# A change to a kernel

A Trainium2 kernel in raw Bass. Each change is traced through the code before it is run; then its result is given, and at the end why.

## The inputs

From the reference program:

~~~python
D_MODEL = 1024
BATCH = 1
SEQ = 256
DEPTH = 2
DEC_BATCH = 8
DEC_SEQ = 4
PAST_LEN = 2048
PAGE_SIZE = 128
N_A_LAYERS = (DEPTH + 1) // 2
N_B_LAYERS = DEPTH // 2
N_VRES = max(N_B_LAYERS - 1, 0)
CHUNK = 128
A_WIDTH = 2 * D_MODEL
A_GROUPS = 8
A_GROUP_DIM = A_WIDTH // A_GROUPS
HEAD_DIM = 64
N_HEADS = D_MODEL // HEAD_DIM
LORA_W = 64
LORA_A = 64
LORA_V = 32
LORA_G = 160
D_FF = 2816
N_EXPERTS = 8
TOP_K = 2
RMS_EPS = 1e-6
LN_EPS = 1e-5
GN_EPS = 64e-5
kernel_name = "gmlp_chunk_rwkv7_hybrid_step"
~~~

The reference program's inputs, by name, type and shape:

~~~text
x_prompt: float32 [1, 256, 1024]
x_sample: float32 [8, 4, 1024]
state_shift: float32 [1, 8, 1024]
state_wkv: float32 [1, 8, 16, 64, 64]
norm_mix_g: float32 [2, 1024]
norm_ffn_g: float32 [2, 1024]
norm_out_g: float32 [1024]
a_w_in: float32 [1, 1024, 4096]
a_b_in: float32 [1, 4096]
a_ln_g: float32 [1, 2048]
a_ln_b: float32 [1, 2048]
a_w_s: float32 [1, 8, 128, 128]
a_b_s: float32 [1, 8, 128]
a_w_out: float32 [1, 2048, 1024]
b_mu: float32 [1, 6, 1024]
b_w_rkv: float32 [1, 3, 1024, 1024]
b_w0: float32 [1, 1024]
b_w1: float32 [1, 1024, 64]
b_w2: float32 [1, 64, 1024]
b_a0: float32 [1, 1024]
b_a1: float32 [1, 1024, 64]
b_a2: float32 [1, 64, 1024]
b_v0: float32 [0, 1024]
b_v1: float32 [0, 1024, 32]
b_v2: float32 [0, 32, 1024]
b_g1: float32 [1, 1024, 160]
b_g2: float32 [1, 160, 1024]
b_k_k: float32 [1, 1024]
b_k_a: float32 [1, 1024]
b_r_k: float32 [1, 16, 64]
b_lnx_g: float32 [1, 1024]
b_lnx_b: float32 [1, 1024]
b_w_out: float32 [1, 1024, 1024]
f_w_gate: float32 [1, 1024, 2816]
f_w_up: float32 [1, 1024, 2816]
f_w_down: float32 [1, 2816, 1024]
m_router: float32 [1, 1024, 8]
m_w_gate: float32 [1, 8, 1024, 2816]
m_w_up: float32 [1, 8, 1024, 2816]
m_w_down: float32 [1, 8, 2816, 1024]
~~~

## The kernel

This version passes the check below. Parts that the changes do not touch are left out, as marked.

~~~python
from contextlib import ExitStack
import concourse.bass as bass
from concourse import mybir
ALU = mybir.AluOpType
ACT = mybir.ActivationFunctionType
AX_X = mybir.AxisListType.X
F32 = mybir.dt.float32
F32R = mybir.dt.float32r
I32 = mybir.dt.int32
U32 = mybir.dt.uint32
P = 128
D, DC = 1024, 8
NP_, NB, NS = 256, 8, 4
SMP = NB * NS
T = NP_ + SMP
TILES = ((0, 128), (128, 128), (256, 32))
# ... lines 17 to 20 left out
LW, LG = 64, 160
E_, CAP = 8, 96
# ... lines 23 to 26 left out
SLOT = 2048
RING = 4
MRING = 8
ARENA = 49328
FRING = 3
HRING = 3
EPIECES = 33
ALL = E_ * EPIECES
def trunk_kernel(nc, a, out):
    with ExitStack() as ctx:
# ... lines 37 to 40 left out
        banks = [ctx.enter_context(nc.psum_tensor(f"bank{i}", [P, 512], F32)) for i in range(8)]
        xT = sb("xT", [P, DC, T])
        vec = sb("vec", [P, 256])
        vecrows = sb("vecrows", [P, 2, P])
        omka = sb("omka", [P, DC])
        ident = sb("ident", [P, P])
        ones = sb("ones", [P, P])
        halves = sb("halves", [P, P])
        eps = sb("eps", [P, 3])
        rt = sb("rt", [P, T])
        rinv = sb("rinv", [P, T])
        with nc.sbuf_tensor("arena", [P, ARENA], F32) as arena:
# ... lines 53 to 84 left out
        with ExitStack() as third:
            third.enter_context(nc.sbuf_tensor("skip_f", [P, 19712], F32))
            vP = third.enter_context(nc.sbuf_tensor("vP", [P, AC, T], F32))
# ... lines 88 to 95 stand in the diff
        rows2 = sb("xrow", [P, 2, D])
        xrow = rows2[0:CAP]
        xgH, xgL = [sb(name, [P, DC, 2 * CAP], F32R) for name in ("xgH", "xgL")]
        ytk_rest = sb("ytk_rest", [P, 4 * D - 4 * DC * CAP])
        emem = sb("emem", [P, 1024])
        xtk = sb("xtk", [P, 3, D])
        yS = sb("yS", [P, D])
# ... lines 103 to 105 left out
        Sx = sb("Sx", [P, 3, 2 * CAP])
        Dh = nc.dram_tensor("token_rows", (T, D), F32, kind="Internal").ap()
# ... lines 108 to 111 left out
        def tokens(off, chunks=DC):
            return view(off, chunks * T, "p (c t) -> p c t", c=chunks)
        def slot(i, pattern, parts=P, n=SLOT, off=0, **kw):
            return view(i * SLOT + off, n, pattern, parts=parts, **kw)
        B = [RING * SLOT + DC * T * k for k in range(10)]
        TOK = B[9] + DC * T
        CHN = TOK + 9 * D
# ... lines 119 to 121 left out
        col, at = {}, 0
# ... lines 123 to 126 left out
        def vcol(name, c):
            return vec[:, col[name] + c:col[name] + c + 1]
# ... lines 129 to 150 left out
        kT, vfT, aT, dT = tokens(B[6]), tokens(B[7]), tokens(B[8]), tokens(B[9])
# ... lines 152 to 166 left out
        XT = view(B[0], 2 * D, "p (i h t) -> p i h t", i=2, h=H)
        X = view(B[0] + 2048, D, "p (h t) -> p h t", h=H)
# ... lines 169 to 176 left out
        lw1 = view(CHN + 3072, T, parts=LW)
        la1 = view(CHN + 3072 + T, T)[LW:P]
# ... lines 179 to 185 left out
        router = view(CHN + 7560, 64, "p (k e) -> p k e", k=DC)
# ... lines 187 to 193 left out
        W1q = view(CHN + 4096, 512, parts=2 * SMP)
        Qs = view(CHN + 4608, 256, "p (q r t) -> p q r t", q=4, r=2)
# ... lines 196 to 202 stand in the diff
        slots_i = eview(128, CAP)
        exp_i = eview(224, E_)
# ... lines 205 to 208 left out
        logit, top, topi, topf = rt3(0), rt3(1), rt3(2, U32), rt3(3)
        oh1, gate, chosen, place, wts = rt3(4), rt3(5), rt3(6), rt3(7), rt3(8)
        most = eview(rbase + 300, 2)
        most_i = eview(rbase + 302, 1).bitcast(I32)
        tokid = eview(rbase + 304, 3)
        pk = eview(rbase + 308, 6, "p (i k) -> p i k", i=3)
        pk1, pk2, pk3 = [eview(rbase + 316 + 8 * k, 6, "p (i k) -> p i k", i=3) for k in range(3)]
        ci = eview(rbase + 340, 6, "p (i k) -> p i k", i=3).bitcast(I32)
        ixi = eview(rbase + 348, E_).bitcast(I32)
# ... lines 218 to 223 stand in the diff
        LAST = E_ - 1
        psel = eview(rbase + 368, 48, "p (i k e) -> p i k e", i=3, k=2)
        S = {}
        for name in """const pool_order vec_in x_in wsS_in vec_ready tr_ready xt_ready sq_ready
# ... lines 228 to 230 left out
            lo1_ready lo1_done lo2_ready lo2_done kvr_ready kvr_done kk_raw kk_sq kn_ready kn_root kk_chain
# ... lines 232 to 238 stand in the diff
            S[name] = sem(name)
        landed = [sem(f"landed{i}") for i in range(MRING)]
# ... lines 241 to 283 left out
        for n, (loads, _, _) in enumerate(pieces):
            sums[n % RING] += 16 * len(loads)
            arrival.append(sums[n % RING])
        dense = sums + [16, 16, 16, 0]
# ... lines 288 to 292 left out
        def norm_pe(k, sq):
            nc.tensor.wait_ge(S["sq_sum"], (DC - 2) * k)
            nc.tensor.matmul(banks[6][:, 0:T], ones[:, :], sq[:, 0, :], start=True, stop=False)
            nc.tensor.wait_ge(S["sq_ready"], DC * k)
            nc.tensor.matmul(banks[6][:, 0:T], ones[:, :], sq[:, DC - 1, :], start=False, stop=True) \
                .then_inc(S["norm_sum"], 1)
# ... lines 299 to 303 left out
                nc.gpsimd.tensor_tensor(sq[:, 0, :], sq[:, 0, :], sq[:, c, :], ALU.add).then_inc(S["sq_sum"], 1)
        def norm_square(k, sq, c):
            nc.scalar.wait_ge(S["xt_ready"], DC * k + c + 1)
            nc.scalar.activation(sq[:, c, :], xT[:, c, :], ACT.Square).then_inc(S["sq_ready"], 1)
# ... lines 308 to 311 left out
        def norm_act(k, sq):
            for c in range(DC):
                norm_square(k, sq, c)
            nc.scalar.wait_ge(S["norm_sum"], k)
            nc.scalar.activation(rt[:, :], banks[6][:, 0:T], ACT.Ln, bias=eps[:, 0:1],
                                 scale=1.0 / D).then_inc(S["rms_ready"], 1)
            nc.scalar.wait_ge(S["rms_ready"], k)
            nc.scalar.activation(rinv[:, :], rt[:, :], ACT.Exp, scale=-0.5).then_inc(S["rinv_ready"], 1)
        def norm_dve(k, gain, dst):
            nc.vector.wait_ge(S["rinv_ready"], k)
            for c in range(DC):
                nc.vector.scalar_tensor_tensor(
                    out=dst[:, c, :], in0=xT[:, c, :], scalar=vec[:, gain + c:gain + c + 1],
                    in1=rinv[:, :], op0=ALU.mult, op1=ALU.mult).then_inc(S["h_ready"], 1)
# ... lines 326 to 380 left out
        def q_wait(eng, what, k):
            name, value = q_at[what, k]
# ... lines 383 to 404 stand in the diff
        TRANSPOSE_AT = (5, 9, 13, 17, 20, 22)
        BON = (6, 7, 0, 1, 2, 3, 6, 7)
# ... lines 407 to 412 stand in the diff
            return slice(64 * h2, 64 * h2 + 64)
        def bc(ap, axis, shape):
            return ap.unsqueeze(axis).to_broadcast(shape)
# ... lines 416 to 429 left out
        def _(sp):
# ... lines 431 to 461 left out
            for st in steps:
# ... lines 463 to 468 left out
                if st[0] == "q_st":
                    p = st[1]
                    q_wait(sp, "q_so", p)
                    sp.dma_start(out["wkv_sample"][0, :, 2 * p:2 * p + 2].rearrange("b h i j -> (h i) b j"), nat[p]) \
                        .then_inc(S["q_out"], 16)
# ... lines 474 to 480 stand in the diff
                sp.wait_ge(S["e_ya"], rd * E_ + (e + 1))
                sp.wait_ge(S["e_yd"], rd * E_ + (e + 1))
                sp.dma_start(Dy[CAP * e:CAP * e + CAP, :], yS[0:CAP, :]).then_inc(S["e_yout"], 16)
            def e_round(rd):
# ... lines 485 to 497 stand in the diff
                sp.dma_start(dst, ytk[0:n, i, 0, :]).then_inc(S["y_out"], 16)
# ... lines 499 to 518 left out
        def _(pool):
            g = nc.gpsimd
            count = [0]
            def step(ins):
                count[0] += 1
                ins.then_inc(S["pool_order"], 1)
                pool.wait_ge(S["pool_order"], count[0])
# ... lines 526 to 634 left out
            for i in range(3):
                g.iota(tokid[:, i:i + 1], pattern=[[0, 1]], base=P * i, channel_multiplier=1,
# ... lines 637 to 642 stand in the diff
            pool.dma_start(outg[:, :], a["norm_out_g"].rearrange("(o n) -> o n", o=1).to_broadcast([P, D])) \
                .then_inc(S["edge_rows"], 16)
# ... lines 645 to 656 stand in the diff
                                         in_offset=bass.IndirectOffsetOnAxis(ap=ixi[0:CAP, e:e + 1], axis=0)) \
                        .then_inc(S["e_rows"], 16)
# ... lines 659 to 683 left out
        def _(act):
# ... lines 685 to 795 left out
            s_.activation(lw1, banks[0][0:LW, 0:T], ACT.Tanh).then_inc(S["lo1_done"], 1)
            s_.activation(la1, banks[0][LW:P, 0:T], ACT.Copy).then_inc(S["lo1_done"], 1)
# ... lines 798 to 812 stand in the diff
# ... lines 813 to 831 left out
            for st in steps:
# ... lines 833 to 908 left out
                elif k == "gx":
                    act.wait_ge(S["gn_root"], DC)
                    for c in range(DC):
# ... lines 912 to 932 stand in the diff
                    s_.activation(xgH[:, 4 * j:4 * j + 4, CAP * (e % 2):CAP * (e % 2) + CAP],
                                  banks[2 + j][:, 0:4 * CAP].rearrange("p (c s) -> p c s", c=4),
                                  ACT.Copy).then_inc(S["e_xga"], 1)
            def e_result(rd, e):
# ... lines 937 to 953 stand in the diff
# ... lines 954 to 1023 left out
        def _(dve):
# ... lines 1025 to 1043 left out
            v.tensor_copy(vec[:, 0:P], banks[7][:, 0:P]).then_inc(S["vec_ready"], 1)
# ... lines 1045 to 1073 left out
                v.tensor_copy(xT[:, c, :], banks[4 + c % 2][:, 0:T]).then_inc(S["xt_ready"], 1)
# ... lines 1075 to 1088 left out
                    v.tensor_copy(vec[:, P:VEC_N], banks[7][:, 0:VEC_N - P]).then_inc(S["vec_ready"], 1)
# ... lines 1090 to 1136 left out
                v.scalar_tensor_tensor(out=fxL[:, c, :], in0=xT[:, c, :], scalar=vcol("norm_ffn_g", c),
                                       in1=fxH[:, c, :].bitcast(F32), op0=ALU.mult, op1=ALU.subtract).then_inc(S["f_xl"], 1)
# ... lines 1139 to 1144 left out
                v.tensor_tensor(xT[:, c, :], banks[c % 4][:, 0:T], xT[:, c, :], ALU.add).then_inc(S["xt_ready"], 1)
# ... lines 1146 to 1152 left out
                v.tensor_tensor(xT[:, c, :], sgF[:, c % 4, :], xT[:, c, :], ALU.add).then_inc(S["xt_ready"], 1)
# ... lines 1154 to 1268 left out
            for st in steps:
# ... lines 1270 to 1345 left out
                elif k == "gate":
                    c = st[1]
                    if c + 2 < DC:
                        gn_scale(c + 2)
# ... lines 1350 to 1359 stand in the diff
                ins.then_inc(S["r_chain"], 1)
            def steps_done():
                dve.wait_ge(S["r_chain"], chain[0])
# ... lines 1363 to 1372 stand in the diff
            steps_done()
# ... lines 1374 to 1381 left out
            steps_done()
            for i, (_, n) in enumerate(TILES):
# ... lines 1384 to 1417 stand in the diff
                    o = CAP * (e % 2)
                    v.tensor_tensor(xgL[:, 4 * j:4 * j + 4, o:o + CAP],
                                    banks[2 + j][:, 0:4 * CAP].rearrange("p (c s) -> p c s", c=4),
                                    xgH[:, 4 * j:4 * j + 4, o:o + CAP].bitcast(F32), ALU.subtract).then_inc(S["e_xgd"], 1)
            def e_result(rd, e):
# ... lines 1423 to 1428 stand in the diff
                trash = (LAST if main(rd) else E_) * CAP
                v.tensor_scalar(pk1, pk, 0.0, None, ALU.is_ge).then_inc(S["c_chain"], 1)
                dve.wait_ge(S["c_chain"], base + 1)
                v.scalar_tensor_tensor(out=pk2, in0=pk, scalar=float(CAP), in1=pk1, op0=ALU.is_lt, op1=ALU.mult) \
                    .then_inc(S["c_chain"], 1)
                v.scalar_tensor_tensor(out=pk3, in0=topf[:, :, 0:2], scalar=float(CAP), in1=pk, op0=ALU.mult,
                                       op1=ALU.add).then_inc(S["c_chain"], 1)
                dve.wait_ge(S["c_chain"], base + 3)
                if main(rd):
                    v.scalar_tensor_tensor(out=pk2, in0=topf[:, :, 0:2], scalar=float(LAST), in1=pk2, op0=ALU.is_lt,
                                           op1=ALU.mult).then_inc(S["c_chain"], 1)
                    dve.wait_ge(S["c_chain"], base + 4)
                v.scalar_tensor_tensor(out=pk1, in0=pk3, scalar=-float(trash), in1=pk2, op0=ALU.add, op1=ALU.mult) \
                    .then_inc(S["c_chain"], 1)
                dve.wait_ge(S["c_chain"], base + (5 if main(rd) else 4))
                v.tensor_scalar(ci, pk1, float(trash), None, ALU.add).then_inc(S["c_idx"], 1)
# ... lines 1445 to 1478 left out
            def combine(rd):
                for i, (_, n) in enumerate(TILES):
                    for k in range(2):
                        dve.wait_ge(S["c_in"], rd * 96 + 96)
                        if k:
# ... lines 1484 to 1513 stand in the diff
                        q = MULT_AT.index(i)
# ... lines 1515 to 1541 left out
                if not main(rd):
                    e_result(rd, E_ - 1)
# ... lines 1544 to 1550 stand in the diff
# ... lines 1551 to 1580 left out
        def _(pe):
# ... lines 1582 to 1742 left out
# ... lines 1743 to 1757 stand in the diff
# ... lines 1758 to 1778 left out
            for n in range(0, 24, 2):
                w = slot(arrived(), "p (k n) -> p k n", k=DC)
                for j in range(2):
                    if n >= 20:
# ... lines 1783 to 1797 stand in the diff
# ... lines 1798 to 1818 left out
            for st in steps:
# ... lines 1820 to 2106 left out
                elif k == "wo":
# ... lines 2108 to 2114 left out
                    for c in range(4):
                        mm = t.matmul(banks[4 + c][:, 0:T], wo[c // 2][:, k_, P * (c % 2):P * (c % 2) + P], yT[:, k_, :],
# ... lines 2117 to 2122 stand in the diff
                    c = 2 * q + j
                    for k in range(DC):
# ... lines 2125 to 2164 stand in the diff
                for i, (_, rows) in enumerate(TILES):
# ... lines 2166 to 2182 stand in the diff
                    if c % 4 == 3:
                        mm.then_inc(S["e_xtr"], 1)
            def product(dst, lhs, rhs, start, stop):
                for m, (l, r) in enumerate(((0, 0), (0, 1), (1, 0))):
                    mm = t.matmul(dst, lhs[l], rhs[r], start=(start and m == 0), stop=(stop and m == 2),
                                  skip_group_check=True)
                return mm
            def e_hidden(rd, e, q):
# ... lines 2191 to 2193 left out
                for j in range(4 if q < 5 else 2):
                    mm = t.transpose(banks[6 + q % 2][:, CAP * j:CAP * j + CAP], hS[:, q % 2, P * j:P * j + P],
                                     ident[0:CAP, 0:CAP])
                mm.then_inc(S["e_htr"], 1)
# ... lines 2198 to 2204 stand in the diff
            def last_combine(hf):
# ... lines 2206 to 2220 left out
                return down(g, 1, 1)
# ... lines 2222 to 2232 stand in the diff
                    if i in UP_AT and (not main(rd) or e or i > 2):
# ... lines 2234 to 2237 left out
                    pe.wait_ge(S["e_lo"], rd * ALL + (g + 1))
# ... lines 2239 to 2245 stand in the diff
                                         [x[:, k, :] for x in w2], kk == 0, kk == DC - 1)
# ... lines 2247 to 2268 left out
                        mm.then_inc(S["last_sx"], 1)
# ... lines 2270 to 2277 stand in the diff
                with pe.Fori(0, 2) as ps:
# ... lines 2279 to 2297 left out
~~~

## The check

Each version is built for the chip and then run in the instruction-level simulator with its race detector on. The run must end, and the outputs must be finite and agree with the reference within bounds. A version can fail by a data race, a semaphore race, a deadlock, NaN or inf, wrong values, a read of memory that it has not written, or a refusal by the build. The simulator fills memory that was never written with NaN and refuses most reads of bytes that still belong to an earlier tile.

## Change 1, to the kernel above

~~~diff
--- before.py
+++ after.py
@@ -88,8 +88,6 @@
         ering = sb("ering", [P, MRING, SLOT])
         wH = sb("wH", [P, HRING, SLOT], F32R)
         wL = sb("wL", [P, HRING, SLOT], F32R)
-        with nc.sbuf_tensor("hrow", [P, 4, D], F32) as hrow:
-            hrow = hrow[:, 1:4, :]
         hH, hL = [sb(name, [P, FC, CAP], F32R) for name in ("hH", "hL")]
         with nc.sbuf_tensor("ytk", [P, 3, 2, D], F32) as ytk:
             pass
@@ -196,7 +194,6 @@
         XTq, Xq, T1q = [view(B[0] + 4352 + 512 * k, 512, "p (h t) -> p h t", parts=2 * SMP, h=H) for k in range(3)]
         SB = slice(SMP, 2 * SMP)
         wkvo = view(CHN + 1024 + 4 * T, 512, "p (c j) -> p c j", c=DC)
-        h3T = tokens(B[8])
         def eview(off, n, pattern=None, parts=P, **kw):
             return view(off, n, pattern, parts=parts, mem=emem, **kw)
         tri = eview(0, P)
@@ -218,6 +215,9 @@
         ost = eview(rbase + 356, 9, "p (k i) -> p k i", k=3)
         w7 = eview(rbase + 476, 9, "p (k i) -> p k i", k=3)
         ost2 = eview(rbase + 486, 3)
+        lnT, rinvT, first_w = eview(760, 3), eview(764, 3), eview(768, 3)
+        gainB = rows2[:, 0, :]
+        hrow = (yS[:, :], rows2[:, 1, :], ytk_rest[:, :])
         r_first = DC + 3 * 5 + 3 + 3 * 5
         SwT = view(CHN + 6848, T, parts=CAP)
         got = (rows2[:, 0, :], rows2[:, 1, :], ytk_rest)
@@ -232,7 +232,7 @@
             rk_ready rb_ready bon_ready scan_ready pc_ready tk_tr tk_act sc_ready ms_ready xt0_ready
             xt_tr x0_ready t1_ready t1_done x_ready x_done w1_ready w1_act w1_dve u_ready u_act u_dve s_ready s_scaled
             s_done y_part y_ready y_done st_out nat_in q_out gn_mean gn_yc gn_sq gn_var
-            gn_root gn_add g_ready yg_ready wo_ready r_const edge_rows r_logit r_chain r_exp r_e r_sel r_pos r_most xtk_dve
+            gn_root gn_add g_ready yg_ready wo_ready r_const edge_rows r_logit r_chain r_exp r_sel r_pos r_most x0_rows x0_high
             h_tr h_act h_dve e_sx e_ix e_it e_rows e_xtr e_xga e_xgd e_piece e_hi e_lo e_sg e_he e_htr e_hh e_hl e_ya e_yd
             e_yout hrow_out c_chain c_idx c_in c_add o_next o_std chunkv_out y_out q_pe q_act q_dve q_pool exp_ready scaled r_done rows_in
             vec2_in x_sq x_scaled last_sx""".split():
@@ -383,22 +383,26 @@
             eng.wait_ge(S[name], value)
         def x_count(i, m, f, x):
             return 18 * i + 4 * (m - 1) + (2 * f + x if m < 5 else f) + 1
+        def eslot(g):
+            return (g + RING) % MRING
+        def hslot(g):
+            return (g + 2) % HRING
         def expert_load(sp, rd, g):
             e, i = g // EPIECES, g % EPIECES
             if i < 20:
                 w = a["m_w_up" if i % 4 >= 2 else "m_w_gate"][0, e].rearrange("(k p) n -> p k n", p=P)
                 src = w[:, 4 * (i % 2):4 * (i % 2) + 4, 512 * (i // 4):512 * (i // 4) + 512]
-                dst = ering[:, g % MRING, :].rearrange("p (k n) -> p k n", k=4)
+                dst = ering[:, eslot(g), :].rearrange("p (k n) -> p k n", k=4)
             elif i < 22:
                 w = a["m_w_up" if i == 21 else "m_w_gate"][0, e].rearrange("(k p) n -> p k n", p=P)
                 src = w[:, :, 2560:FF]
-                dst = ering[:, g % MRING, :].rearrange("p (k n) -> p k n", k=DC)
+                dst = ering[:, eslot(g), :].rearrange("p (k n) -> p k n", k=DC)
             else:
                 src = a["m_w_down"][0].rearrange("e (r k p) n -> (e r) p k n", k=2, p=P)[e * 11 + (i - 22)]
-                dst = ering[:, g % MRING, :].rearrange("p (k n) -> p k n", k=2)
+                dst = ering[:, eslot(g), :].rearrange("p (k n) -> p k n", k=2)
             if not main(rd) or g >= MRING:
                 sp.wait_ge(S["e_lo"], rd * ALL + (g - MRING + 1))
-            sp.dma_start(dst, src).then_inc(landed[g % MRING], 16)
+            sp.dma_start(dst, src).then_inc(landed[eslot(g)], 16)
         SILU_AT = (2, 6, 10, 14, 18, 21)
         MULT_AT = (4, 8, 12, 16, 20, 22)
         HID_AT = (6, 10, 14, 18, 21, 23)
@@ -407,6 +411,8 @@
         GATE_AT = (0, 4, 8, 12, 16, 20)
         UP_AT = (2, 6, 10, 14, 18, 21)
         ADD_AT = (14, 17, 20, 23, 26, 29)
+        ROWS_AT = (5, 6, 7, 0, 1, 3)
+        FIRST_AT = (2, 6, 7, 5)
         def main(rd):
             return isinstance(rd, int)
         def hrows(h2):
@@ -474,7 +480,6 @@
             sp.wait_ge(S["end_rows"], 3)
             sp.dma_start(out["wkv_prompt"][0, 0].rearrange("(c h) i j -> (h i) c j", h=2), wkvo).then_inc(S["st_out"], 16)
             stream(len(pieces) - 1, len(pieces))
-            sp.wait_ge(S["wo_ready"], DC)
             sp.wait_ge(S["yg_ready"], DC)
             sp.wait_ge(S["q_out"], 16 * DC)
             def y_store(rd, e):
@@ -485,13 +490,17 @@
                 for g in range(ALL):
                     if g > EPIECES and g % EPIECES == 12:
                         y_store(rd, g // EPIECES - 1)
+                    if main(rd) and g == RING:
+                        sp.wait_ge(S["wo_ready"], DC)
+                    if main(rd) and g == 18:
+                        rows_store()
                     expert_load(sp, rd, g)
                 if not main(rd):
                     y_store(rd, E_ - 1)
-            for i, (t0, n) in enumerate(TILES):
-                sp.wait_ge(S["h_act"], i + 1)
-                sp.wait_ge(S["h_dve"], i + 1)
-                sp.dma_start(Dh[t0:t0 + n, :], hrow[0:n, i, :]).then_inc(S["hrow_out"], 16)
+            def rows_store():
+                for i, (t0, n) in enumerate(TILES):
+                    sp.wait_ge(S["h_dve"], i + 1)
+                    sp.dma_start(Dh[t0:t0 + n, :], hrow[i][0:n, :]).then_inc(S["hrow_out"], 16)
             def store(i):
                 n = TILES[i][1]
                 dst = out["y_sample"].rearrange("b t d -> (b t) d") if i == 2 else out["y_prompt"][0, P * i:P * i + P, :]
@@ -637,6 +646,10 @@
                        allow_small_or_imprecise_dtypes=True).then_inc(S["r_const"], 1)
             g.memset(pk, 0.0).then_inc(S["r_const"], 1)
             g.memset(topf, 0.0).then_inc(S["r_const"], 1)
+            pool.wait_ge(S["rows_in"], 64)
+            pool.wait_ge(S["vec_ready"], 2)
+            gain3 = vec[:, col["norm_ffn_g"] + 8:col["norm_ffn_g"] + 16]
+            g.tensor_tensor(router, router, bc(gain3, 2, [P, DC, E_]), ALU.mult).then_inc(S["r_const"], 1)
             step(g.memset(yS[0:1, :], 0.0))
             for e in (LAST, E_):
                 pool.dma_start(Dy[CAP * e:CAP * e + 1, :], yS[0:1, :]).then_inc(S["edge_rows"], 16)
@@ -645,12 +658,14 @@
             for c in range(DC):
                 pool.wait_ge(S["r_chain"], c + 1)
                 g.tensor_tensor(yT[:, c, :], yT[:, c, :], bonT[:, c, :], ALU.add).then_inc(S["gn_add"], 1)
+            q_wait(pool, "q_so", DC - 1)
+            pool.dma_start(gainB, a["norm_ffn_g"][1:2, :].to_broadcast([P, D])).then_inc(S["edge_rows"], 16)
             norm_add(3, tokens(B[9]))
-            pool.wait_ge(S["edge_rows"], 48)
+            pool.wait_ge(S["edge_rows"], 64)
             pool.wait_ge(S["hrow_out"], 48)
             def e_round(rd):
-                for e in range(E_):
-                    pool.wait_ge(S["e_it"], rd * E_ + (e + 1))
+                for e in range(0 if rd else 1, E_):
+                    pool.wait_ge(S["e_it"], rd * E_ + e)
                     if rd or e >= 2:
                         pool.wait_ge(S["e_xtr"], rd * 2 * E_ + 2 * (e - 1))
                     g.indirect_dma_start(out=xrow[:, e % 2, :], out_offset=None, in_=Dh[:, :],
@@ -798,15 +813,18 @@
             act.wait_ge(S["lo1_ready"], 2)
             s_.activation(lg1[:, 0, :], banks[2][:, 0:T], ACT.Sigmoid).then_inc(S["lo1_done"], 1)
             s_.activation(lg1[0:LG - P, 1, :], banks[3][0:LG - P, 0:T], ACT.Sigmoid).then_inc(S["lo1_done"], 1)
-            for n in range(16):
+            def decay_rate(n):
                 act.wait_ge(S["lo2_ready"], n + 1)
-                dst, name = (dT, "b_w0") if n < 8 else (aT, "b_a0")
-                s_.activation(dst[:, n % 8, :], banks[4 + n % 4][:, 0:T], ACT.Sigmoid, bias=vcol(name, n % 8)) \
+                dst, name = (aT, "b_a0") if n % 2 else (dT, "b_w0")
+                s_.activation(dst[:, n // 2, :], banks[4 + n % 4][:, 0:T], ACT.Sigmoid, bias=vcol(name, n // 2)) \
                     .then_inc(S["lo2_done"], 1)
             for n in range(16):
                 act.wait_ge(S["kvr_ready"], n + 1)
                 dst = (kT[:, n % 8, :], vfT[:, n % 8, :])[n // 8]
                 s_.activation(dst, banks[n % 4][:, 0:T], ACT.Copy).then_inc(S["kvr_done"], 1)
+                if n < 4:
+                    for m in range(4 * n, 4 * n + 4):
+                        decay_rate(m)
                 if n == 8:
                     for c in range(DC):
                         act.wait_ge(S["kk_raw"], c + 1)
@@ -912,21 +930,11 @@
                         s_.activation(rstd[:, c, :], rstd[:, c, :], ACT.Exp, scale=-0.5).then_inc(S["gn_root"], 1)
             act.wait_ge(S["q_out"], 16 * DC)
             act.wait_ge(S["st_out"], 16)
-            norm_act(3, tokens(B[9]))
-            for n in range(0, 6, 2):
-                act.wait_ge(S["h_tr"], n + 1)
-                i, q = n // 2, n % 2
-                rows = TILES[i][1]
-                s_.activation(hrow[0:rows, i, 512 * q:512 * q + 512], banks[2 + n % 4][0:rows, :], ACT.Copy) \
-                    .then_inc(S["h_act"], 1)
-            act.wait_ge(S["r_e"], 3)
-            for i, (_, n) in enumerate(TILES):
-                s_.activation(wts[0:n, i, 1:2], wts[0:n, i, 0:1], ACT.Exp).then_inc(S["r_exp"], 1)
             def e_w_high(rd, g):
-                act.wait_ge(landed[g % MRING], dense[g % MRING] + rd * (16 * ALL // MRING) + 16 * (g // MRING + 1))
+                act.wait_ge(landed[eslot(g)], dense[eslot(g)] + rd * (16 * ALL // MRING) + 16 * (g // MRING + 1))
                 if not (main(rd) and g < HRING):
                     act.wait_ge(S["e_piece"], rd * ALL + (g - HRING + 1))
-                s_.activation(wH[:, g % HRING, :], ering[:, g % MRING, :], ACT.Copy).then_inc(S["e_hi"], 1)
+                s_.activation(wH[:, hslot(g), :], ering[:, eslot(g), :], ACT.Copy).then_inc(S["e_hi"], 1)
             def e_x_high(rd, e):
                 for j in range(2):
                     act.wait_ge(S["e_xtr"], rd * 2 * E_ + (2 * e + j + 1))
@@ -937,17 +945,49 @@
                 act.wait_ge(S["e_piece"], rd * ALL + (e + 1) * EPIECES)
                 if not main(rd) or e:
                     act.wait_ge(S["e_yout"], rd * 16 * E_ + 16 * e - (0 if main(rd) else 16))
+                else:
+                    act.wait_ge(S["hrow_out"], 48)
                 s_.activation(yS[0:CAP, 0:512], banks[4][0:CAP, :], ACT.Copy).then_inc(S["e_ya"], 1)
-            for n in range(0, 6, 2):
-                act.wait_ge(S["h_tr"], 6 + n + 1)
-                i, q = n // 2, n % 2
+            sq3 = tokens(B[9])
+            for c in range(4):
+                norm_square(3, sq3, c)
+            e_w_high(0, 0)
+            norm_square(3, sq3, 4)
+            e_w_high(0, 1)
+            for c in range(5, DC):
+                norm_square(3, sq3, c)
+            act.wait_ge(S["norm_sum"], 3)
+            for rows, lo, hi in ((P, 0, 2), (SMP, 2, 3)):
+                s_.activation(lnT[0:rows, lo:hi], banks[2][0:rows, lo:hi], ACT.Ln, bias=eps[0:rows, 0:1],
+                              scale=1.0 / D).then_inc(S["rms_ready"], 1)
+            act.wait_ge(S["rms_ready"], 4)
+            for rows, lo, hi in ((P, 0, 2), (SMP, 2, 3)):
+                s_.activation(rinvT[0:rows, lo:hi], lnT[0:rows, lo:hi], ACT.Exp, scale=-0.5).then_inc(S["rinv_ready"], 1)
+            for n in range(6):
+                act.wait_ge(S["h_tr"], n + 1)
+                i, q = n % 3, n // 3
                 rows = TILES[i][1]
-                s_.activation(xtk[0:rows, i, 512 * q:512 * q + 512], banks[4 + n % 4][0:rows, :], ACT.Copy) \
+                s_.activation(xtk[0:rows, i, 512 * q:512 * q + 512], banks[ROWS_AT[n]][0:rows, :], ACT.Copy) \
                     .then_inc(S["h_act"], 1)
+            act.wait_ge(S["r_sel"], 6)
+            act.wait_ge(S["rinv_ready"], 4)
+            for i, (_, n) in enumerate(TILES):
+                s_.activation(wts[0:n, i, 1:2], wts[0:n, i, 0:1], ACT.Exp, scale=rinvT[0:n, i:i + 1]).then_inc(S["r_exp"], 1)
+            s_.preload_act_table_set("silu_and_others")
+            for c in range(DC):
+                if c % 4 == 0:
+                    act.wait_ge(S["x0_rows"], c // 4 + 1)
+                elif c % 4 == 2:
+                    act.wait_ge(S["e_xtr"], c // 4 + 1)
+                mm = s_.activation(xgH[:, c, 0:CAP], banks[FIRST_AT[c // 2]][:, CAP * (c % 2):CAP * (c % 2) + CAP], ACT.Copy,
+                                   scale=vcol("norm_ffn_g", DC + c))
+                if c % 2:
+                    mm.then_inc(S["e_xga" if c % 4 == 3 else "x0_high"], 1)
             def e_round(rd):
-                e_w_high(rd, 0)
-                e_w_high(rd, 1)
-                e_x_high(rd, 0)
+                if not main(rd):
+                    e_w_high(rd, 0)
+                    e_w_high(rd, 1)
+                    e_x_high(rd, 0)
                 for g in range(ALL):
                     e, i = g // EPIECES, g % EPIECES
                     if i == 0 and e:
@@ -1350,10 +1390,15 @@
                     dve.wait_ge(S["gn_add"], DC + c + 1)
                     dve.wait_ge(S["g_ready"], c + 1)
                     v.tensor_tensor(yT[:, c, :], banks[c % 4][:, 0:T], yT[:, c, :], ALU.mult).then_inc(S["yg_ready"], 1)
+            def e_w_low(rd, g):
+                dve.wait_ge(S["e_hi"], rd * ALL + (g + 1))
+                v.tensor_tensor(wL[:, hslot(g), :], ering[:, eslot(g), :], wH[:, hslot(g), :].bitcast(F32),
+                                ALU.subtract).then_inc(S["e_lo"], 1)
             for c in range(DC):
+                if c == 6:
+                    e_w_low(0, 0)
                 dve.wait_ge(S["wo_ready"], c + 1)
                 v.tensor_tensor(xT[:, c, :], banks[(c + 4) % 8][:, 0:T], xT[:, c, :], ALU.add).then_inc(S["xt_ready"], 1)
-            norm_dve(3, col["norm_ffn_g"] + 8, tokens(B[8]))
             chain = [DC]
             def step(ins):
                 chain[0] += 1
@@ -1363,10 +1408,10 @@
             def link(ins):
                 step(ins)
                 steps_done()
-            dve.wait_ge(S["r_const"], 9)
+            dve.wait_ge(S["r_const"], 10)
             dve.wait_ge(S["r_logit"], 1)
             for i, (_, n) in enumerate(TILES):
-                step(v.tensor_copy(logit[0:n, i, 0:8], banks[(0, 7, 1)[i]][0:n, 8 * i:8 * i + 8]))
+                step(v.tensor_copy(logit[0:n, i, 0:8], banks[4][0:n, 8 * i:8 * i + 8]))
             steps_done()
             for i, (_, n) in enumerate(TILES):
                 step(v.max(out=top[0:n, i, 0:8], in_=logit[0:n, i, 0:8]))
@@ -1384,34 +1429,34 @@
                 v.scalar_tensor_tensor(out=chosen[0:n, i, 0:8], in0=exp_i[0:n, :], scalar=topf[0:n, i, 1:2],
                                        in1=oh1[0:n, i, 0:8], op0=ALU.is_equal, op1=ALU.add).then_inc(S["r_sel"], 1)
             for i, (_, n) in enumerate(TILES):
-                v.tensor_tensor(wts[0:n, i, 0:1], top[0:n, i, 1:2], top[0:n, i, 0:1], ALU.subtract).then_inc(S["r_e"], 1)
-            for n in range(1, 6, 2):
-                dve.wait_ge(S["h_tr"], n + 1)
-                i, q = n // 2, n % 2
-                rows = TILES[i][1]
-                v.tensor_copy(hrow[0:rows, i, 512 * q:512 * q + 512], banks[2 + n % 4][0:rows, :]).then_inc(S["h_dve"], 1)
+                v.tensor_tensor(wts[0:n, i, 0:1], top[0:n, i, 1:2], top[0:n, i, 0:1], ALU.subtract).then_inc(S["r_sel"], 1)
+            dve.wait_ge(S["rinv_ready"], 4)
+            dve.wait_ge(S["r_sel"], 3)
+            for i, (_, n) in enumerate(TILES):
+                v.tensor_tensor(first_w[0:n, i:i + 1], chosen[0:n, i, 0:1], rinvT[0:n, i:i + 1], ALU.mult).then_inc(S["r_sel"], 1)
             dve.wait_ge(S["r_pos"], 1)
             for i, (_, n) in enumerate(TILES):
-                link(v.tensor_copy(place[0:n, i, 0:8], banks[1][0:n, 32 + 8 * i:40 + 8 * i]))
+                step(v.tensor_copy(place[0:n, i, 0:8], banks[4][0:n, 32 + 8 * i:40 + 8 * i]))
+            steps_done()
+            dve.wait_ge(S["r_sel"], 9)
+            for i, (_, n) in enumerate(TILES):
+                v.tensor_scalar(Sx[0:n, i, 0:CAP], slots_i[0:n, :], place[0:n, i, 0:1], first_w[0:n, i:i + 1],
+                                ALU.is_equal, ALU.mult).then_inc(S["e_sx"], 1)
             def e_slots(rd, e):
-                if not main(rd) or e >= 2:
-                    dve.wait_ge(S["e_ix"], rd * E_ + (e - 1))
+                if main(rd) and e == 2:
+                    dve.wait_ge(S["e_xtr"], 2)
+                elif not main(rd) or e > 2:
+                    dve.wait_ge(S["e_ix"], rd * E_ + (e - 2))
                 o = CAP * (e % 2)
                 for i, (_, n) in enumerate(TILES):
                     v.tensor_scalar(Sx[0:n, i, o:o + CAP], slots_i[0:n, :], place[0:n, i, e:e + 1],
                                     chosen[0:n, i, e:e + 1], ALU.is_equal, ALU.mult).then_inc(S["e_sx"], 1)
             def e_index(rd, e):
-                dve.wait_ge(S["e_ix"], rd * E_ + (e + 1))
+                dve.wait_ge(S["e_ix"], rd * E_ + e)
                 v.tensor_copy(ixi[0:CAP, e:e + 1], banks[3][0:CAP, 500:501]).then_inc(S["e_it"], 1)
-            e_slots(0, 0)
-            v.reduce_max(most[:, 0:1], banks[1][:, 64:72], AX_X).then_inc(S["r_most"], 1)
-            e_index(0, 0)
+            v.reduce_max(most[:, 0:1], banks[4][:, 64:72], AX_X).then_inc(S["r_most"], 1)
             dve.wait_ge(S["r_most"], 1)
             v.tensor_copy(most_i, most[:, 0:1]).then_inc(S["r_most"], 1)
-            def e_w_low(rd, g):
-                dve.wait_ge(S["e_hi"], rd * ALL + (g + 1))
-                v.tensor_tensor(wL[:, g % HRING, :], ering[:, g % MRING, :], wH[:, g % HRING, :].bitcast(F32),
-                                ALU.subtract).then_inc(S["e_lo"], 1)
             def e_x_low(rd, e):
                 for j in range(2):
                     dve.wait_ge(S["e_xga"], rd * 2 * E_ + (2 * e + j + 1))
@@ -1423,6 +1468,8 @@
                 dve.wait_ge(S["e_piece"], rd * ALL + (e + 1) * EPIECES)
                 if not main(rd) or e:
                     dve.wait_ge(S["e_yout"], rd * 16 * E_ + 16 * e - (0 if main(rd) else 16))
+                else:
+                    dve.wait_ge(S["hrow_out"], 48)
                 v.tensor_copy(yS[0:CAP, 512:1024], banks[5][0:CAP, :]).then_inc(S["e_yd"], 1)
             def c_index(rd):
                 base = 0 if main(rd) else rd * 4 + 1
@@ -1484,30 +1531,52 @@
                             dve.wait_ge(S["c_add"], rd * 6 + 6 + (2 * i + 1))
                         v.scalar_tensor_tensor(out=xtk[0:n, i, :], in0=ytk[0:n, i, k, :], scalar=wts[0:n, i, 3 + k:4 + k],
                                                in1=xtk[0:n, i, :], op0=ALU.mult, op1=ALU.add).then_inc(S["c_add"], 1)
-            for i, (_, n) in enumerate(TILES):
-                dve.wait_ge(S["r_exp"], 3)
-                link(v.tensor_scalar(wts[0:n, i, 2:3], wts[0:n, i, 1:2], 1.0, None, ALU.add))
-                link(v.reciprocal(wts[0:n, i, 3:4], wts[0:n, i, 2:3]))
-                link(v.tensor_tensor(wts[0:n, i, 4:5], wts[0:n, i, 1:2], wts[0:n, i, 3:4], ALU.mult))
-                for k in range(2):
-                    link(v.scalar_tensor_tensor(out=psel[0:n, i, k, :], in0=exp_i[0:n, :], scalar=topf[0:n, i, k:k + 1],
-                                                in1=place[0:n, i, 0:8], op0=ALU.is_equal, op1=ALU.mult,
-                                                accum_out=pk[0:n, i, k:k + 1]))
-            for n in range(1, 6, 2):
-                dve.wait_ge(S["h_tr"], 6 + n + 1)
-                i, q = n // 2, n % 2
-                rows = TILES[i][1]
-                v.tensor_copy(xtk[0:rows, i, 512 * q:512 * q + 512], banks[4 + n % 4][0:rows, :]).then_inc(S["xtk_dve"], 1)
+            def weights_chain():
+                for i, (_, n) in enumerate(TILES):
+                    dve.wait_ge(S["r_exp"], 3)
+                    link(v.tensor_scalar(wts[0:n, i, 2:3], wts[0:n, i, 1:2], 1.0, None, ALU.add))
+                    link(v.reciprocal(wts[0:n, i, 3:4], wts[0:n, i, 2:3]))
+                    link(v.tensor_tensor(wts[0:n, i, 4:5], wts[0:n, i, 1:2], wts[0:n, i, 3:4], ALU.mult))
+                    for k in range(2):
+                        link(v.scalar_tensor_tensor(out=psel[0:n, i, k, :], in0=exp_i[0:n, :], scalar=topf[0:n, i, k:k + 1],
+                                                    in1=place[0:n, i, 0:8], op0=ALU.is_equal, op1=ALU.mult,
+                                                    accum_out=pk[0:n, i, k:k + 1]))
+            def token_row(i):
+                n = TILES[i][1]
+                dve.wait_ge(S["h_act"], 6)
+                dve.wait_ge(S["edge_rows"], 64)
+                v.scalar_tensor_tensor(out=hrow[i][0:n, :], in0=xtk[0:n, i, :], scalar=rinvT[0:n, i:i + 1],
+                                       in1=gainB[0:n, :], op0=ALU.mult, op1=ALU.mult).then_inc(S["h_dve"], 1)
+            def x_low_first(j):
+                for c in range(4 * j, 4 * j + 4):
+                    if c % 4 == 0:
+                        dve.wait_ge(S["x0_high"], j + 1)
+                    elif c % 4 == 2:
+                        dve.wait_ge(S["e_xga"], j + 1)
+                    mm = v.scalar_tensor_tensor(out=xgL[:, c, 0:CAP],
+                                                in0=banks[FIRST_AT[c // 2]][:, CAP * (c % 2):CAP * (c % 2) + CAP],
+                                                scalar=vcol("norm_ffn_g", DC + c), in1=xgH[:, c, 0:CAP].bitcast(F32),
+                                                op0=ALU.mult, op1=ALU.subtract)
+                mm.then_inc(S["e_xgd"], 1)
+            x_low_first(0)
+            e_w_low(0, 1)
+            x_low_first(1)
             def e_round(rd):
                 if not main(rd):
                     e_slots(rd, 0)
                     e_index(rd, 0)
-                e_w_low(rd, 0)
-                e_w_low(rd, 1)
-                e_x_low(rd, 0)
-                c_index(rd)
+                    e_w_low(rd, 0)
+                    e_w_low(rd, 1)
+                    e_x_low(rd, 0)
+                    c_index(rd)
                 for g in range(ALL):
                     e, i = g // EPIECES, g % EPIECES
+                    if main(rd) and g in (3, 5, 7):
+                        token_row((g - 3) // 2)
+                    if main(rd) and g == 10:
+                        weights_chain()
+                    if main(rd) and g == 12:
+                        c_index(rd)
                     if i == 0 and e:
                         e_result(rd, e - 1)
                     if i in MULT_AT:
@@ -1544,7 +1613,7 @@
                     combine(rd)
             e_round(0)
             assert chain[0] == r_first
-            dve.wait_ge(S["edge_rows"], 48)
+            dve.wait_ge(S["edge_rows"], 64)
             with dve.If(dve.value_load(most_i[0:1, 0:1], min_val=0, max_val=T) > CAP):
                 add_last(0)
                 add_last(1)
@@ -1743,15 +1812,14 @@
             s_ = arrived()
             w2v = (slot(s_, None, parts=LW, n=D), slot(s_, None, n=D, off=D)[LW:P])
             pe.wait_ge(S["end_rows"], 2)
-            for n in range(16):
-                if n % 8 == 0:
-                    pe.wait_ge(S["lo1_done"], n // 8 + 1)
-                if n >= 4:
-                    pe.wait_ge(S["lo2_done"], n - 3)
-                c = n % 8
-                t.matmul(banks[4 + n % 4][:, 0:T], w2v[n // 8][:, P * c:P * c + P], (lw1, la1)[n // 8],
-                         start=True, stop=True).then_inc(S["lo2_ready"], 1)
-            pe.wait_ge(S["lo1_done"], 4)
+            pe.wait_ge(S["lo1_done"], 2)
+            def decay_rate(c):
+                for half in range(2):
+                    n = 2 * c + half
+                    if n >= 4:
+                        pe.wait_ge(S["lo2_done"], n - 3)
+                    t.matmul(banks[4 + n % 4][:, 0:T], w2v[half][:, P * c:P * c + P], (lw1, la1)[half],
+                             start=True, stop=True).then_inc(S["lo2_ready"], 1)
             def bonus(c):
                 pe.wait_ge(S["rk_ready"], c + 1)
                 if 2 <= c < 6:
@@ -1783,15 +1851,20 @@
                         pe.wait_ge(S["r_done"], n + j - 19)
                     elif n >= 4:
                         pe.wait_ge(S["kvr_done"], n + j - 3)
+                    elif n == 2:
+                        pe.wait_ge(S["lo1_done"], 4)
                     m = n // 8
                     project(banks[(n + j) % 4][:, 0:T], lambda k: w[:, k, P * j:P * j + P], (m1T, m0T, m1T)[m], DC,
                             "kvr_ready", 8 + 8 * m)
+                    if n + j < 4:
+                        decay_rate(2 * (n + j))
+                        decay_rate(2 * (n + j) + 1)
                 if n == 10:
                     for c in range(DC):
                         pe.wait_ge(S["kk_sq"], c + 1)
-                        if c < 4:
-                            pe.wait_ge(S["lo2_done"], 13 + c)
-                        else:
+                        if c == 0:
+                            pe.wait_ge(S["lo2_done"], 16)
+                        elif c >= 4:
                             pe.wait_ge(S["kn_root"], c - 3)
                         t.matmul(banks[4 + c % 4][:, 0:T], halves[:, :], kkT[:, c, :], start=True, stop=True) \
                             .then_inc(S["kn_ready"], 1)
@@ -2117,6 +2190,19 @@
                                       start=(k_ == 0), stop=(k_ == DC - 1))
                         if k_ == DC - 1:
                             mm.then_inc(S["wo_ready"], 1)
+            def row_logits(c):
+                pe.wait_ge(S["xt_ready"], 3 * DC + c + 1)
+                for i, (t0, n) in enumerate(TILES):
+                    mm = t.matmul(banks[4][0:n, 8 * i:8 * i + 8], xT[:, c, t0:t0 + n], router[:, c, :],
+                                  start=(c == 0 and i == 0), stop=(c == DC - 1), skip_group_check=True)
+                return mm
+            def row_transposes(n):
+                i, q = n % 3, n // 3
+                t0, rows = TILES[i]
+                for j in range(4):
+                    mm = t.transpose(banks[ROWS_AT[n]][0:rows, P * j:P * j + P], xT[:, 4 * q + j, t0:t0 + rows], ident[:, :])
+                mm.then_inc(S["h_tr"], 1)
+            pe.wait_ge(S["r_const"], 10)
             for q in range(2, 4):
                 w = slot(arrived(), "p (k n) -> p k n", k=DC)
                 for j in range(2):
@@ -2125,40 +2211,36 @@
                         mm = t.matmul(banks[c - 4][:, 0:T], w[:, k, P * j:P * j + P], yT[:, k, :],
                                       start=(k == 0), stop=(k == DC - 1))
                     mm.then_inc(S["wo_ready"], 1)
-            pe.wait_ge(S["xt_ready"], 3 * DC + 4)
-            norm_pe(3, tokens(B[9]))
-            pe.wait_ge(S["rows_in"], 64)
-            for k in range(DC):
-                pe.wait_ge(S["h_ready"], 2 * DC + k + 1)
+                    if c < DC - 1:
+                        row_logits(2 * c - 8)
+                        row_logits(2 * c - 7)
+            row_transposes(0)
+            row_logits(DC - 2)
+            row_logits(DC - 1).then_inc(S["r_logit"], 1)
+            sq3 = tokens(B[9])
+            pe.wait_ge(S["sq_sum"], 3 * (DC - 2))
+            pe.wait_ge(S["sq_ready"], 3 * DC)
+            for c in (0, DC - 1):
                 for i, (t0, n) in enumerate(TILES):
-                    mm = t.matmul(banks[(0, 7, 1)[i]][0:n, 8 * i:8 * i + 8], h3T[:, k, t0:t0 + n], router[:, k, :],
-                                  start=(k == 0), stop=(k == DC - 1))
-            mm.then_inc(S["r_logit"], 1)
-            for n in range(6):
-                i, q = n // 2, n % 2
-                t0, rows = TILES[i]
-                if n >= 4:
-                    pe.wait_ge(S["h_act" if n % 2 == 0 else "h_dve"], 1)
-                for j in range(4):
-                    mm = t.transpose(banks[2 + n % 4][0:rows, P * j:P * j + P], h3T[:, 4 * q + j, t0:t0 + rows], ident[:, :])
-                mm.then_inc(S["h_tr"], 1)
+                    mm = t.matmul(banks[2][0:n, i:i + 1], sq3[:, c, t0:t0 + n], ones[:, 0:1],
+                                  start=(c == 0 and i == 0), stop=(c > 0), skip_group_check=True)
+            mm.then_inc(S["norm_sum"], 1)
+            for n in range(1, 6):
+                row_transposes(n)
             pe.wait_ge(S["r_sel"], 3)
-            pe.wait_ge(S["r_const"], 9)
             first = True
             for i, (_, n) in enumerate(TILES):
                 for j in range(i + 1):
                     nj = TILES[j][1]
                     lhs = tri[0:n, 0:n] if j == i else ones[0:nj, 0:n]
-                    t.matmul(banks[1][0:n, 32 + 8 * i:40 + 8 * i], lhs, chosen[0:nj, j, 0:8],
+                    t.matmul(banks[4][0:n, 32 + 8 * i:40 + 8 * i], lhs, chosen[0:nj, j, 0:8],
                              start=first, stop=(j == i), skip_group_check=True)
                     first = False
             for j in range(3):
                 nj = TILES[j][1]
-                mm = t.matmul(banks[1][:, 64:72], ones[0:nj, :], chosen[0:nj, j, 0:8], start=False, stop=(j == 2),
+                mm = t.matmul(banks[4][:, 64:72], ones[0:nj, :], chosen[0:nj, j, 0:8], start=False, stop=(j == 2),
                               skip_group_check=True)
             mm.then_inc(S["r_pos"], 1)
-            pe.wait_ge(S["h_act"], 3)
-            pe.wait_ge(S["h_dve"], 3)
             def e_index(rd, e):
                 pe.wait_ge(S["e_sx"], rd * 3 * E_ + 3 * (e + 1))
                 o = CAP * (e % 2)
@@ -2166,17 +2248,17 @@
                     mm = t.matmul(banks[3][0:CAP, 500:501], Sx[0:rows, i, o:o + CAP], tokid[0:rows, i:i + 1],
                                   start=(i == 0), stop=(i == 2))
                 mm.then_inc(S["e_ix"], 1)
-            e_index(0, 0)
-            for n in range(6):
-                i, q = n // 2, n % 2
-                t0, rows = TILES[i]
-                if n >= 4:
-                    pe.wait_ge(S["h_act"] if n % 2 == 0 else S["xtk_dve"], 4 if n % 2 == 0 else 1)
-                for j in range(4):
-                    mm = t.transpose(banks[4 + n % 4][0:rows, P * j:P * j + P], xT[:, 4 * q + j, t0:t0 + rows], ident[:, :])
-                mm.then_inc(S["h_tr"], 1)
+            pe.wait_ge(S["e_sx"], 3)
+            for c in range(DC):
+                if c % 4 == 0:
+                    pe.wait_ge(S["h_act"], 3 * (c // 4) + 3)
+                for i, (_, n) in enumerate(TILES):
+                    mm = t.matmul(banks[FIRST_AT[c // 2]][:, CAP * (c % 2):CAP * (c % 2) + CAP], xtk[0:n, i, P * c:P * c + P],
+                                  Sx[0:n, i, 0:CAP], start=(i == 0), stop=(i == 2))
+                if c % 2:
+                    mm.then_inc(S["e_xtr" if c % 4 == 3 else "x0_rows"], 1)
             def e_tokens(rd, e):
-                pe.wait_ge(S["e_rows"], rd * 16 * E_ + 16 * (e + 1))
+                pe.wait_ge(S["e_rows"], rd * 16 * E_ + 16 * e)
                 for c in range(DC):
                     mm = t.transpose(banks[2 + c // 4][:, CAP * (c % 4):CAP * (c % 4) + CAP],
                                      xrow[:, e % 2, P * c:P * c + P], ident[0:CAP, 0:CAP])
@@ -2198,7 +2280,7 @@
             def down(g, k, hf):
                 i = g % EPIECES
                 r = i - 22
-                w2 = [x[:, g % HRING, :].rearrange("p (k n) -> p k n", k=2) for x in (wH, wL)]
+                w2 = [x[:, hslot(g), :].rearrange("p (k n) -> p k n", k=2) for x in (wH, wL)]
                 return product(banks[4 + hf][0:CAP, :], [x[:, 2 * r + k, :] for x in (hH, hL)],
                                [x[:, k, 512 * hf:512 * hf + 512] for x in w2],
                                i == 22 and k == 0, i == 32 and k == 1)
@@ -2222,11 +2304,13 @@
             def e_round(rd):
                 if not main(rd):
                     e_index(rd, 0)
-                e_tokens(rd, 0)
+                    e_tokens(rd, 0)
                 for g in range(ALL):
                     e, i = g // EPIECES, g % EPIECES
                     o = CAP * (e % 2)
-                    if i == 0:
+                    if main(rd) and g < 2:
+                        pe.wait_ge(S["e_xgd"], g + 1)
+                    elif i == 0:
                         pe.wait_ge(S["e_xgd"], rd * 2 * E_ + 2 * (e + 1))
                     if i in GATE_AT and (not main(rd) or e or i):
                         pe.wait_ge(S["e_sg"], rd * 6 * E_ + (6 * e + GATE_AT.index(i)))
@@ -2239,7 +2323,7 @@
                     if i < 22:
                         kn, half = (4, i % 2) if i < 20 else (DC, 0)
                         b, w = ((i % 4) // 2, 512) if i < 20 else (i - 20, 256)
-                        w2 = [x[:, g % HRING, :].rearrange("p (k n) -> p k n", k=kn) for x in (wH, wL)]
+                        w2 = [x[:, hslot(g), :].rearrange("p (k n) -> p k n", k=kn) for x in (wH, wL)]
                         for k in range(kn):
                             kk = kn * half + k
                             mm = product(banks[b][0:CAP, 0:w], [x[:, kk, o:o + CAP] for x in (xgH, xgL)],
@@ -2270,8 +2354,6 @@
                 if main(rd):
                     pe.wait_ge(S["e_yd"], E_)
                     last_combine(1)
-            pe.wait_ge(S["h_act"], 6)
-            pe.wait_ge(S["xtk_dve"], 3)
             pe.wait_ge(S["r_most"], 2)
             e_round(0)
             with pe.If(pe.value_load(most_i[0:1, 0:1], min_val=0, max_val=T) > CAP):
~~~

### Trace

1. Hunks in order.
   - `hrow` overlay and `h3T` dropped.
   - New `lnT`, `rinvT`, `first_w` (emem 760–770), `gainB` (`rows2[:,0]`), and `hrow` as three 1024-word buffers.
   - Semaphores `r_e`, `xtk_dve` out; `x0_rows`, `x0_high` in.
   - `eslot`, `hslot` rotate the rings. SP moves its `wo_ready` wait to g=4 and the row stores to g=18.
   - Pool scales `router`, loads `gainB`, and gathers from e=1.
   - ACT and PE interleave `decay_rate` with the projections. ACT gets per-token norms and a first expert taken from `xtk`.
   - DVE gets an early `e_w_low`, `first_w`, `token_row` and `weights_chain`.
   - PE gets `row_logits` (bank 4), row sums (bank 2), transposes (5,6,7,0,1,3) and selection matmuls (2,6,7,5).

2. Space. `hrow` left its scope before `hH`, `hL` were made (2×22×96=4224 words, taking FC=22 from D_FF), so nothing grows. `ytk_rest` is 4096−3072=1024 words, which fits D.

3. Ring addresses, taking ering at the arena start.
   - Slots 4..7 are words 8192–16384 (B0..B3). wH slots run 16384–22528, wL 22528–28672.
   - g=0 lands in ering slot 4, wH slot 2 (20480–22528, B5/B6) and wL slot 2 (26624–28672, exactly B8). g=1 uses wH slot 0 and wL slot 0.
   - Does a load of g 0..3 overwrite something `wo` still reads? Its weights are in slots 0..3, guarded by `g == RING` waiting `wo_ready` 8. The address of `yT` is left out. B7 would be free of all of these but wL slot 0, which g=1 uses; no printed line puts it elsewhere.

4. Ring counts. `landed[eslot(g)]` expects `dense[...]+16*(g//8+1)`. g=0 and g=4 are first uses of slots 4 and 0; g=8 returns to slot 4 for its second use, after `e_lo` ≥ 1. 264 divides by 8 and by 3, so later rounds keep phase.

5. Decay order.
   - PE n=2c+half uses `lw1` for even n and `la1` for odd; ACT writes dT for even n, aT for odd, with `n // 2`. They match.
   - Deadlock? PE projects 0, issues n=0..3 unwaited, projects 1, then needs `lo2_done` 1. ACT gets `kvr_ready` 1, copies, and runs decays 0..3. This repeats to n=15.
   - Bank 0 is covered by `lo1_done` 2, banks 2 and 3 by the wait for 4 at n==2. Banks 4..7 at n==10 are covered by `lo2_done` 16.
   - Later readers of aT, dT are left out. A wait of 9+c for aT still suffices (2c+2 ≤ 9+c for c ≤ 7); the dT wait cannot be seen.

6. Router. Pool waits `rows_in` 64 and `vec_ready` 2, scales, and makes `r_const` 10; PE and DVE both wait 10. PE's removed `rows_in` wait is therefore carried. Where SP issues `rows_in` is left out.

7. Logits.
   - `row_logits(0)` waits `xt_ready` 25, so DVE has finished bank 4 from `wo` c=0. After c=6 PE asks for 30, needing `wo_ready` 6, already given.
   - DVE at c=6 stops for `e_hi` 1. ACT supplies it after four squares and a load that waits for `yg_ready` and `q_out`, not for `wo_ready`. No cycle.
   - One `start` at c=0,i=0 clears all four quadrants; other columns overwrite first, then add, as the Trainium skill states for clear written bits.
   - Positions restart bank 4 after `r_sel` 3, behind the logit copies.

8. Norm. The sums write bank 2 after `sq_ready` 24, which needs all eight adds, so bank 2's reader is done. Two Ln raise `rms_ready` from 2 to 4, two Exp raise `rinv_ready` from 2 to 4; every waiter asks 4. Positive `rinv` does not change the ranking, and `Exp` with `scale=rinvT` restores the weight.

9. `r_sel`: 3 `chosen`, 3 differences, 3 `first_w`. ACT's 6 and DVE's 9 are met in one engine's order. ACT needs 6 and DVE needs `rinv_ready` 4, which ACT issues before that wait; no cycle.

10. First expert banks.
    - PE c=0..3 writes 2, 6 after `h_act` 3 (banks 5,6,7 read); c=4..7 writes 7, 5 after `h_act` 6.
    - Do ACT and DVE meet in a bank? Reads against reads collide by the skill's PSUM page. ACT reads a bank pair on `x0_rows` or `e_xtr`; DVE reads it only after `x0_high` (c=1,5) or `e_xga` (c=3,7). Separate in time.
    - The second group's `start` in a bank clears only bits; the first group is complete.
    - PE g=0 needs chunks 0..3 and `e_xgd` 1, g=1 needs chunks 4..7 and `e_xgd` 2. Later uses of banks 2, 3, 6, 7 stand behind that.

11. Shifted counts. Main gives `e_ix`, `e_it` 7 and `e_rows` 112. At rd=1, e=0 they reach 8, 8, 128, the values `rd*E_+e` and `rd*16*E_+16*e` ask. `e_sx` stays 24, `e_xtr` 16. Sx slot 0 is rewritten at e=2 after `e_xtr` 2; slot 1 at e=3 after `e_ix` 1, which is expert 1.

12. Token rows.
    - DVE g=3,5,7 wait `h_act` 6 and `edge_rows` 64 (two edge rows, `outg`, `gainB`), so the edge DMAs are done with `yS`.
    - SP stores at g=18 behind `h_dve`. Its load 17 needs `e_lo` 10, reachable without the stores.
    - Gather e=1 overwrites `rows2[:,1]` after `hrow_out` 48; e=2 overwrites `gainB` after that too. Both halves of `e_result(0,0)` wait `hrow_out` 48 before `yS`.
    - The `gainB` DMA itself is gated by `q_so` and the `gn` chain, not `q_out`. Whether `nat` lies at TOK+1664..2688 is left out.

13. Chain count: 8+15+3+15 still equals `r_first`; `weights_chain` at g=10 precedes `c_index` at g=12. `combine` reads `xtk` after DVE's `h_act` 6, replacing `xtk_dve`.

14. Operands. `scale=vcol(...)` and `rinvT` are [P,1] pointers, which ACTIVATE takes; DVE's new PSUM reads have one PSUM tensor each. Emem 760–770 collides only if `rbase` exceeds 271; its value is left out, and 232 would leave a gap.

15. Weighing. No printed line fails. The riskiest access is the early write of g=0 and g=1 into old arena space, closed for weights by `g == RING` and by `yg_ready`/`q_out`; the unseen `yT`, dT waits and `nat` leave a data race as the main alternative. The forecast is a pass.

Verdict before the run: it passes the check (chance of passing: 70 in 100).

### Result

The version passed the check. It also gave the right result on a Trainium2 chip.

## Why change 1 passed

A near version failed with a data race:

~~~text
PsumBankConflict: PSUM bank conflict (core 0): DVE READ(bank4) and the earlier PE WRITE(bank4) both use PSUM bank 4, partitions 0-31, and nothing orders them: the earlier instruction is PE instruction #5511 and engine DVE is only synchronized with PE instructions through #5506.
Prior Instruction I-16497 :  PE Matmult out=[dt.float32@bank4_set+25:[[512, 128], [1, 1]]] in=[dt.float32@ones_set:[[128, 128], [1, 1]], dt.float32@arena_set+31072:[[49328, 128], [1, 128]]] start_tensor_calc=False stop_tensor_calc=True tile_size=(128, 128) tile_position=(0, 0) 
[cut]
~~~

From that version to this one (the hunks that bear on the fault; 9 others are left out):

~~~diff
--- before.py
+++ after.py
@@ -957,5 +959,5 @@
             act.wait_ge(S["norm_sum"], 3)
             for rows, lo, hi in ((P, 0, 2), (SMP, 2, 3)):
-                s_.activation(lnT[0:rows, lo:hi], banks[4][0:rows, 24 + lo:24 + hi], ACT.Ln, bias=eps[0:rows, 0:1],
+                s_.activation(lnT[0:rows, lo:hi], banks[2][0:rows, lo:hi], ACT.Ln, bias=eps[0:rows, 0:1],
                               scale=1.0 / D).then_inc(S["rms_ready"], 1)
             act.wait_ge(S["rms_ready"], 4)
@@ -2216,6 +2223,6 @@
             for c in (0, DC - 1):
                 for i, (t0, n) in enumerate(TILES):
-                    mm = t.matmul(banks[4][0:n, 24 + i:25 + i], sq3[:, c, t0:t0 + n], ones[:, 0:1],
-                                  start=False, stop=(c > 0), skip_group_check=True)
+                    mm = t.matmul(banks[2][0:n, i:i + 1], sq3[:, c, t0:t0 + n], ones[:, 0:1],
+                                  start=(c == 0 and i == 0), stop=(c > 0), skip_group_check=True)
             mm.then_inc(S["norm_sum"], 1)
             for n in range(1, 6):
~~~

The weakest place is PE's row sums for the last norm, issued right after `row_logits(DC - 1).then_inc(S["r_logit"], 1)` while DVE copies the logits out of bank 4. The line that keeps it right is `t.matmul(banks[2][0:n, i:i + 1], sq3[:, c, t0:t0 + n], ones[:, 0:1],`: the sums go to bank 2.

Bank 2 is free by then. `sq_ready` 24 needs every square, so `xt_ready` 32 and DVE's last `wo` reads. Bank 4 is next written by the position sums, behind `r_sel` 3, which follows DVE's logit copies.

The near version wrote `banks[4][0:n, 24 + i:25 + i]`. Its blamed matmul is `bank4_set+25` with `stop_tensor_calc=True` and input `arena_set+31072`: that is c=7, i=1, since 28928 + 7·288 + 128 = 31072. It is the fifth of six sums, so #5506 is likely the `r_logit` matmul and the DVE read likely `v.tensor_copy(logit...)`; the message does not print the DVE instruction.

Different columns do not help. The rule, in the message and in the Trainium skill's PSUM page, is that two engines on one bank and quadrant must be ordered.

The trace in hindsight. The forecast was right. Steps 7 and 8 decide it: bank 4 waits for `r_sel` 3, and the sums write bank 2 after its reader.

Step 3 is false in "exactly B8": wL slot 2 is words 26624–28672, while B8 runs 26624–28928, 2304 words.

Step 10 names only banks 5, 6, 7 for `h_act` 3 and does not say what frees bank 2 from ACT's `Ln`. The same wait does, since ACT waits `rms_ready` 4 before those copies; `pe.wait_ge(S["e_sx"], 3)` covers it too, since `first_w` needs `rinv_ready` 4.

Step 15 ranked the arena write above the bank choice; the near run failed on the bank. The `yT`, dT, `nat` and `rbase` doubts (steps 3, 5, 12, 14) rested on left-out lines; the pass settles them for this run.

To carry over. When a change adds a small PSUM result, check whether another engine may still be reading that bank, even at other columns; put it in a bank whose last reader is covered by a wait already on the path, and check what wait guards that bank's next write.
